# Feed-forward start-up and hand-over: reordered operand splits, spread rows and bank waits in the first Strassen-type pair, and residual rows reloaded one by one

A Trainium2 kernel in raw Bass, reviewed for correctness before it was run.

## The reference

~~~python
import jax, jax.numpy as jnp
from jax import lax
import numpy as np
D_MODEL = 1024
BATCH = 1
SEQ = 256
DEPTH = 1
DEC_BATCH = 1
DEC_SEQ = 1024
PAST_LEN = 256
GRID_W = 64
N_DIR = 2
HG_WIDTH = 512
HG_HEADS = 4
HG_DK = 128
HG_DV = HG_WIDTH // HG_HEADS
HG_CHUNK = 16
LRU_WIDTH = 512
LRU_BLOCKS = 8
LRU_BLOCK = LRU_WIDTH // LRU_BLOCKS
LRU_C = 8.0
CONV_W = 4
CONV_LEFT = 2
D_FF = 4 * D_MODEL
EPS = 1e-6
POS_BASE = 10000.0
HG_QF = N_DIR * HG_HEADS * HG_DK
SPLITS = (HG_QF, 2 * HG_QF, 2 * HG_QF + HG_WIDTH, 2 * HG_QF + 2 * HG_WIDTH,
          2 * HG_QF + 2 * HG_WIDTH + LRU_WIDTH)
IN_COLS = 2 * HG_QF + 2 * HG_WIDTH + 2 * LRU_WIDTH
MIX_WIDTH = HG_WIDTH + LRU_WIDTH
kernel_name = "hybrid_hgrn2_rglru_diffusion_step"
def rms_norm(x, gain):
    xf = x.astype(jnp.float32)
    y = xf * lax.rsqrt(jnp.mean(xf * xf, axis=-1, keepdims=True) + EPS)
    return (y * gain.astype(jnp.float32)).astype(x.dtype)
def grid_pos_embed(n_tok, dtype):
    rows = n_tok // GRID_W
    rr, cc = jnp.meshgrid(jnp.arange(rows), jnp.arange(GRID_W), indexing='ij')
    quarter = D_MODEL // 4
    omega = 1.0 / (POS_BASE ** (jnp.arange(quarter, dtype=jnp.float32) / quarter))
    def emb(pos):
        ang = pos.reshape(-1, 1).astype(jnp.float32) * omega
        return jnp.concatenate([jnp.sin(ang), jnp.cos(ang)], axis=-1)
    return jnp.concatenate([emb(rr), emb(cc)], axis=-1).astype(dtype)
def hgrn2_chunkwise(q, logf, v, s0):
    B, T, H, K = q.shape
    C = HG_CHUNK
    N = T // C
    k = -jnp.expm1(logf)
    qc, kc, vc, lf = [a.reshape(B, N, C, H, -1) for a in (q, k, v, logf)]
    b = jnp.cumsum(lf, axis=2)
    mask = jnp.tril(jnp.ones((C, C), dtype=bool))[None, None, :, :, None, None]
    rel = b[:, :, :, None] - b[:, :, None, :]
    decay = jnp.where(mask, jnp.exp(jnp.minimum(rel, 0.0)), 0.0)
    attn = jnp.einsum('bnthk,bnshk,bntshk->bnhts', qc, kc, decay)
    o_intra = jnp.einsum('bnhts,bnshv->bnthv', attn, vc)
    b_last = b[:, :, -1]
    k_dec = kc * jnp.exp(b_last[:, :, None] - b)
    d_state = jnp.einsum('bnshk,bnshv->bnhkv', k_dec, vc)
    chunk_decay = jnp.exp(b_last)
    def step(s, inp):
        dec, ds = inp
        return dec[..., None] * s + ds, s
    s_fin, s_in = lax.scan(step, s0, (jnp.moveaxis(chunk_decay, 1, 0),
                                      jnp.moveaxis(d_state, 1, 0)))
    s_in = jnp.moveaxis(s_in, 0, 1)
    o_inter = jnp.einsum('bnthk,bnhkv->bnthv', qc * jnp.exp(b), s_in)
    return (o_intra + o_inter).reshape(B, T, H, -1), s_fin
def block_diag(x, w, bias):
    xb = x.reshape(x.shape[0], x.shape[1], LRU_BLOCKS, LRU_BLOCK)
    return jnp.einsum('btnd,nde->btne', xb, w).reshape(x.shape) + bias
def rglru_scan(x, wa, ba, wx, bx, lam, h0):
    r = jax.nn.sigmoid(block_diag(x, wa, ba))
    i = jax.nn.sigmoid(block_diag(x, wx, bx))
    log_a = -LRU_C * r * jax.nn.softplus(-lam)
    a = jnp.exp(log_a)
    u = jnp.sqrt(-jnp.expm1(2.0 * log_a)) * (i * x)
    u = u.at[:, 0].add(a[:, 0] * h0)
    def comb(left, right):
        a1, b1 = left
        a2, b2 = right
        return a1 * a2, a2 * b1 + b2
    _, h = lax.associative_scan(comb, (a, u), axis=1)
    return h, h[:, -1]
def dwconv_centred(x, w, bias):
    T = x.shape[1]
    xp = jnp.pad(x, ((0, 0), (CONV_LEFT, CONV_W - 1 - CONV_LEFT), (0, 0)))
    out = bias
    for j in range(CONV_W):
        out = out + xp[:, j:j + T] * w[j]
    return out
def mixer(h, p, l, hg_s0, lru_s0):
    f32 = jnp.float32
    B, T, _ = h.shape
    proj = h @ p['w_in'][l]
    hq, hf, hi, hgate, lx, lg = jnp.split(proj, SPLITS, axis=-1)
    q = jax.nn.silu(hq.astype(f32)).reshape(B, T, N_DIR, HG_HEADS, HG_DK)
    lb = jnp.cumsum(jax.nn.softmax(p['hg_lb_logits'].astype(f32), axis=0), axis=0)[l]
    fz = hf.astype(f32).reshape(B, T, N_DIR, HG_HEADS, HG_DK)
    logf = jnp.log(lb + (1.0 - lb) * jax.nn.sigmoid(fz))
    v = hi.astype(f32).reshape(B, T, HG_HEADS, HG_DV)
    o_f, s_f = hgrn2_chunkwise(q[:, :, 0], logf[:, :, 0], v, hg_s0[:, 0])
    o_b, s_b = hgrn2_chunkwise(jnp.flip(q[:, :, 1], 1), jnp.flip(logf[:, :, 1], 1),
                               jnp.flip(v, 1), hg_s0[:, 1])
    o = o_f + jnp.flip(o_b, 1)
    o = rms_norm(o, p['hg_norm_gain'][l]) * jax.nn.silu(hgate.astype(f32)).reshape(B, T, HG_HEADS, HG_DV)
    hg_out = o.reshape(B, T, HG_WIDTH)
    xc = dwconv_centred(lx.astype(f32), p['conv_w'][l].astype(f32), p['conv_b'][l].astype(f32))
    h_f, e_f = rglru_scan(xc, p['lru_wa'][l, 0].astype(f32), p['lru_ba'][l, 0].astype(f32),
                          p['lru_wx'][l, 0].astype(f32), p['lru_bx'][l, 0].astype(f32),
                          p['lru_lambda'][l, 0].astype(f32), lru_s0[:, 0])
    h_b, e_b = rglru_scan(jnp.flip(xc, 1), p['lru_wa'][l, 1].astype(f32), p['lru_ba'][l, 1].astype(f32),
                          p['lru_wx'][l, 1].astype(f32), p['lru_bx'][l, 1].astype(f32),
                          p['lru_lambda'][l, 1].astype(f32), lru_s0[:, 1])
    lru_out = (h_f + jnp.flip(h_b, 1)) * jax.nn.gelu(lg.astype(f32))
    mix = jnp.concatenate([hg_out, lru_out], axis=-1).astype(h.dtype) @ p['w_out'][l]
    return mix, jnp.stack([s_f, s_b], axis=1), jnp.stack([e_f, e_b], axis=1)
def run_trunk(x, cond, p, hg_init, lru_init):
    hg_fin, lru_fin = [], []
    for l in range(DEPTH):
        m = (jax.nn.silu(cond.astype(jnp.float32)) @ p['w_ada'][l].astype(jnp.float32)
             + p['b_ada'][l].astype(jnp.float32))[:, None, :].astype(x.dtype)
        sh1, sc1, g1, sh2, sc2, g2 = jnp.split(m, 6, axis=-1)
        h = rms_norm(x, p['norm1_gain'][l]) * (1.0 + sc1) + sh1
        mix, s_hg, s_lru = mixer(h, p, l, hg_init[:, l].astype(jnp.float32),
                                 lru_init[:, l].astype(jnp.float32))
        x = x + g1 * mix
        h = rms_norm(x, p['norm2_gain'][l]) * (1.0 + sc2) + sh2
        ff = jnp.square(jax.nn.relu(h @ p['w_ff1'][l])) @ p['w_ff2'][l]
        x = x + g2 * ff
        hg_fin.append(s_hg)
        lru_fin.append(s_lru)
    y = rms_norm(x, p['final_gain'])
    return y, jnp.stack(hg_fin, axis=1), jnp.stack(lru_fin, axis=1)
def setup_inputs(seed: int = 0) -> dict:
    key = jax.random.key(seed)
    ks = jax.random.split(key, 26)
    def nrm(k, shape, s):
        return jax.random.normal(k, shape, jnp.float32) * s
    a8 = jax.random.uniform(ks[20], (DEPTH, N_DIR, LRU_WIDTH), jnp.float32, minval=0.9, maxval=0.999)
    a = a8 ** (1.0 / LRU_C)
    lam = jnp.log(a) - jnp.log1p(-a)
    return {
        'x_prompt': nrm(ks[0], (BATCH, SEQ, D_MODEL), 1.0),
        'x_sample': nrm(ks[1], (DEC_BATCH, DEC_SEQ, D_MODEL), 1.0),
        'c': nrm(ks[2], (DEC_BATCH, D_MODEL), 1.0),
        'state_hgrn': nrm(ks[3], (DEC_BATCH, DEPTH, N_DIR, HG_HEADS, HG_DK, HG_DV), 0.3),
        'state_rglru': nrm(ks[4], (DEC_BATCH, DEPTH, N_DIR, LRU_WIDTH), 0.5),
        'c_ctx': nrm(ks[5], (D_MODEL,), 1.0),
        'w_ada': nrm(ks[6], (DEPTH, D_MODEL, 6 * D_MODEL), 0.5 * D_MODEL ** -0.5),
        'b_ada': nrm(ks[7], (DEPTH, 6 * D_MODEL), 0.02),
        'norm1_gain': 1.0 + nrm(ks[8], (DEPTH, D_MODEL), 0.02),
        'norm2_gain': 1.0 + nrm(ks[9], (DEPTH, D_MODEL), 0.02),
        'w_in': nrm(ks[10], (DEPTH, D_MODEL, IN_COLS), D_MODEL ** -0.5),
        'hg_lb_logits': nrm(ks[11], (DEPTH + 1, N_DIR, HG_HEADS, HG_DK), 0.5),
        'hg_norm_gain': 1.0 + nrm(ks[12], (DEPTH, HG_HEADS, HG_DV), 0.02),
        'conv_w': nrm(ks[13], (DEPTH, CONV_W, LRU_WIDTH), CONV_W ** -0.5),
        'conv_b': nrm(ks[14], (DEPTH, LRU_WIDTH), 0.02),
        'lru_wa': nrm(ks[15], (DEPTH, N_DIR, LRU_BLOCKS, LRU_BLOCK, LRU_BLOCK), LRU_BLOCK ** -0.5),
        'lru_ba': nrm(ks[16], (DEPTH, N_DIR, LRU_WIDTH), 0.02),
        'lru_wx': nrm(ks[17], (DEPTH, N_DIR, LRU_BLOCKS, LRU_BLOCK, LRU_BLOCK), LRU_BLOCK ** -0.5),
        'lru_bx': nrm(ks[18], (DEPTH, N_DIR, LRU_WIDTH), 0.02),
        'lru_lambda': lam,
        'w_out': nrm(ks[21], (DEPTH, MIX_WIDTH, D_MODEL), MIX_WIDTH ** -0.5),
        'w_ff1': nrm(ks[22], (DEPTH, D_MODEL, D_FF), D_MODEL ** -0.5),
        'w_ff2': nrm(ks[23], (DEPTH, D_FF, D_MODEL), D_FF ** -0.5),
        'final_gain': 1.0 + nrm(ks[24], (D_MODEL,), 0.02),
    }
def reference(x_prompt, x_sample, c, state_hgrn, state_rglru, c_ctx, w_ada, b_ada,
              norm1_gain, norm2_gain, w_in, hg_lb_logits, hg_norm_gain, conv_w, conv_b,
              lru_wa, lru_ba, lru_wx, lru_bx, lru_lambda, w_out, w_ff1, w_ff2, final_gain):
    p = {'w_ada': w_ada, 'b_ada': b_ada, 'norm1_gain': norm1_gain, 'norm2_gain': norm2_gain,
         'w_in': w_in, 'hg_lb_logits': hg_lb_logits, 'hg_norm_gain': hg_norm_gain,
         'conv_w': conv_w, 'conv_b': conv_b, 'lru_wa': lru_wa, 'lru_ba': lru_ba,
         'lru_wx': lru_wx, 'lru_bx': lru_bx, 'lru_lambda': lru_lambda, 'w_out': w_out,
         'w_ff1': w_ff1, 'w_ff2': w_ff2, 'final_gain': final_gain}
    bp = x_prompt.shape[0]
    hg_zero = jnp.zeros((bp, DEPTH, N_DIR, HG_HEADS, HG_DK, HG_DV), jnp.float32)
    lru_zero = jnp.zeros((bp, DEPTH, N_DIR, LRU_WIDTH), jnp.float32)
    y_prompt, hg_ctx, lru_ctx = run_trunk(x_prompt, c_ctx[None, :], p, hg_zero, lru_zero)
    new_state_hgrn = hg_ctx.astype(x_prompt.dtype)
    new_state_rglru = lru_ctx.astype(x_prompt.dtype)
    xs = x_sample + grid_pos_embed(x_sample.shape[1], x_sample.dtype)[None]
    y_sample, _, _ = run_trunk(xs, c, p, state_hgrn, state_rglru)
    return (y_prompt, y_sample, new_state_hgrn, new_state_rglru)
_drawn_inputs = setup_inputs
def setup_inputs(seed=0):
    import zlib
    import numpy as np
    out = dict(_drawn_inputs(seed))
    spreads = {}
    factors = {'state_hgrn': 64.0,
     'state_rglru': 3.594,
     'norm1_gain': 3.32,
     'norm2_gain': 18.345,
     'hg_norm_gain': 23.437,
     'lru_ba': 21.96,
     'lru_bx': 8.0,
     'final_gain': 24.529}
    for name, (base, spread) in spreads.items():
        noise = np.random.default_rng([zlib.crc32(name.encode()), seed]).standard_normal(out[name].shape)
        drawn = base * np.exp(spread * noise) if base else spread * noise
        out[name] = __import__('jax').numpy.asarray(drawn.astype(out[name].dtype))
    for name, factor in factors.items():
        out[name] = (out[name] * factor).astype(out[name].dtype)
    return out
~~~

## The kernel before

This version passed the check below.

Parts that the change does not touch are left out, as marked.

~~~python
import concourse.bass as bass
from concourse import mybir
from contextlib import ExitStack
F32 = mybir.dt.float32
F32R = mybir.dt.float32r
I32 = mybir.dt.int32
ALU = mybir.AluOpType
ACT = mybir.ActivationFunctionType
P = 128
D_MODEL = 1024
CTX, LAT = 256, 1024
TOKENS = CTX + LAT
GRID_W = 64
KT = D_MODEL // P
IN_BLOCKS, FF_BLOCKS, ADA_BLOCKS = 32, 32, 48
HEADS, DIRS = 4, 2
CHUNKS = TOKENS // P
CTX_CHUNKS = CTX // P
EPS = 1e-6
LRU_C = 8.0
CONV_LEFT = 2
TOK_BLOCKS = ((0, 256), (256, 512), (768, 512))
SEGS = ((0, CTX, 0), (CTX, LAT, 1))
GROUPS = ((0, 2), (2, 4), (6, 4))
T_F0, T_F1, T_GATE, T_Q0, T_Q1, T_V, T_LX, T_LG = range(8)
PER_HEAD = 8
VEC = {}
# ... lines 28 to 32 left out
NVEC = _at
LEVELS = 7
MASKED = 5
MASKS = 1 + DIRS * MASKED
POS_COLS = 4 * (LAT // GRID_W) + 4 * GRID_W
KB = 1024
BASE = 16512
AREA = BASE + 3328
# ... lines 41 to 59 left out
REST = 2 * P
# ... lines 61 to 75 left out
def modulation_and_input(nc, g, a):
    ctx = ExitStack()
    with ctx:
        sem = lambda n: ctx.enter_context(nc.semaphore(n))
# ... lines 80 to 96 left out
        PAIRS_OF_BANKS = ((0, 1), (2, 3), (6, 7))
# ... lines 98 to 117 left out
        def _(act):
# ... lines 119 to 130 left out
            nc.scalar.activation(root[:, :], g.bank[5][:, 0:CHUNKS], ACT.Sqrt, bias=g.eps[:, 0:1],
                                 scale=1.0 / D_MODEL).then_inc(rooted, 1)
            for b, (t0, n) in enumerate(TOK_BLOCKS):
                act.wait_ge(spread, b + 1)
# ... lines 135 to 144 left out
        def _(pe):
# ... lines 146 to 173 left out
            for k in range(2):
                condition(k)
            pe.wait_ge(rstd_ready, 1)
            pe.wait_ge(moved, moves[CHUNKS])
            for b, (c0, kc) in enumerate(GROUPS):
# ... lines 179 to 190 left out
        def _(dve):
            nc.vector.memset(g.ones[:, :], 1.0).then_inc(g.constants_ready, 1)
            nc.vector.memset(g.eps[:, :], EPS).then_inc(setup, 1)
            nc.vector.memset(rows[:, :], 0.0).then_inc(zeroed, 1)
            nc.vector.memset(g.mod_rows[:, :], 0.0).then_inc(zeroed, 1)
            def move(c):
# ... lines 197 to 204 left out
                for r in range(2):
                    row = 2 * (c - CTX_CHUNKS) + r
                    nc.vector.tensor_tensor(
                        x[:, 0:4, c * P + r * GRID_W:c * P + (r + 1) * GRID_W],
                        low[:, :].rearrange("p (f t) -> p f t", f=4)[:, :, r * GRID_W:(r + 1) * GRID_W],
                        pos_r[:, :, row:row + 1].broadcast_to([P, 4, GRID_W]), ALU.add).then_inc(moved, 1)
                nc.vector.tensor_tensor(
                    x[:, 4:8, at_c].rearrange("p f (r c) -> p f r c", r=2),
                    high[:, :].rearrange("p (f r c) -> p f r c", f=4, r=2),
                    pos_c[:, :, :].unsqueeze(2).broadcast_to([P, 4, 2, GRID_W]), ALU.add).then_inc(moved, 1)
            def add_up(c):
                s = c % 2
# ... lines 217 to 231 left out
            dve.wait_ge(rooted, 1)
            nc.vector.reciprocal(rstd[:, :], root[:, :]).then_inc(rstd_ready, 1)
            dve.wait_ge(rows_turned, 1)
            modulation_add(nc, g, g.bank[6], 0, 0, 4).then_inc(mod_ready, 1)
# ... lines 236 to 243 left out
class Norm:
    PAIRS = KT // 2
# ... lines 246 to 263 left out
    def scalar_scale(self, act):
        nc, g = self.nc, self.g
        nc.scalar.activation(self.root[:, :], g.bank[5][:, 0:CHUNKS], ACT.Sqrt, bias=g.eps[:, 0:1],
                             scale=1.0 / D_MODEL).then_inc(self.rooted, 1)
        if self.source is not None:
            for s in range(2):
# ... lines 270 to 282 left out
    def tensor(self, pe):
        nc, g = self.nc, self.g
        pe.wait_ge(self.rstd_ready, 1)
        for b, (c0, kc) in enumerate(GROUPS):
            for c in range(kc):
# ... lines 288 to 291 left out
    def vector_scale(self, dve):
        nc, g = self.nc, self.g
        dve.wait_ge(self.rooted, 1)
        nc.vector.reciprocal(self.rstd[:, :], self.root[:, :]).then_inc(self.rstd_ready, 1)
        if self.source is not None:
            for s in range(2):
# ... lines 298 to 322 left out
    def first_products(self, pe, banks, signal):
# ... lines 324 to 326 left out
        for k in range(KT):
            self.wait_tile(pe, k)
            for s in range(2):
                for b, (t0, n) in enumerate(TOK_BLOCKS):
# ... lines 331 to 333 left out
                    if k == KT - 1:
                        last.then_inc(signal(s, b), 1)
def split_weights(nc, act, dve, i, s, ring):
    if act is not None:
        act.wait_ge(ring.raw_in[s], i * 16 + 16)
        if not first(i):
            act.wait_ge(ring.used[s], i)
        nc.scalar.activation(ring.hi[:, s, :], ring.raw[:, s, :], ACT.Copy).then_inc(ring.hi_ready[s], 1)
    if dve is not None:
        dve.wait_ge(ring.hi_ready[s], i + 1)
        nc.vector.tensor_tensor(ring.lo[:, s, :], ring.raw[:, s, :], ring.hi[:, s, :].bitcast(F32),
                                ALU.subtract).then_inc(ring.lo_ready[s], 1)
class Ring:
    def __init__(self, nc, name, kb, sem=None, raw_slots=2):
# ... lines 348 to 355 left out
SLOTS = 3 * PER_HEAD
LEAD = 4
(S_SELF, S_LEVELS, S_HALF32, S_HALF64, S_KEYS, S_ADD, S_ADD2, S_OUT, S_OUT2, S_SUM, S_SPREAD) = (
    0, 1, 6, 7, 8, 9, 10, 11, 12, 13, 14)
S_GATES = 15
S_TURN = S_LEVELS + 1
EARLY, LATE = (0, 1, 2, 4, 5, 6), (3, 7)
SPLIT_AT = {4: (0,), 5: (1, 2), 6: (3, 4), 7: (5,)}
S_EARLY = 8
OUT_UNITS = 3 * KT
S_HEAD_SPLIT = S_GATES + 1
S_LATE_WEIGHTS = S_GATES + 3
FIRST_BANKS = (0, 1, 3, 4, 5, 6)
MIX_BANKS = (3, 4, 5, 6, 7)
LATE_BANKS = (2, 4, 5, 6, 7)
STATE_ORDER = ((0, 0), (1, 0), (0, 1), (1, 2), (0, 2), (1, 1))
# ... lines 372 to 419 left out
STATE_STEPS = sum(len(state_steps(d, n)) - 1 for d, n in STATE_ORDER)
CONV_N = 7
SERIES = 8
SMALL_STEPS = 4 + 2 + 5 + (SERIES - 1) + 4
class FeedForward:
    H = TOKENS + 2
    AT = {0: 0, 1: CTX + 2}
    SHIFT = slice(CTX, CTX + 2)
    HALF = LAT // 2
    PAIRS = FF_BLOCKS // 2
    QUARTER = TOKENS // 4
    SUM_BANK, SPREAD_BANKS = 3, (4, 3)
    CTX_BANKS, PLAIN_BANKS = (6, 7), ((0, 1), (2, 5))
    BANK_OF = {1: 3, 6: 4, 5: 0, 7: 1, 2: 2, 3: 5, 4: 6}
    CTX_BANK = 7
    S1, S3, S2, S4 = range(4)
    SLOT_ORDER = (S2, S1, S3, S4)
    UNITS = 3 * KT
    UNIT_BANKS = (3, 4, 7, 0)
    TURN_BANKS = ((1, 2), (5, 6))
    PER = UNITS // 4
    RING = 8
    SIZES = (2,) + (4,) * 7 + (2,)
    LAST_BLOCKS = (1, 2, 0)
    def __init__(self, nc, g, a, sem):
# ... lines 445 to 451 left out
        self.t_raw, self.t_lo, self.t_hi = (list(t) for t in zip(*(
            both(f"t{i + 1}", half, kb(128 + 16 * i), kb(120 + 16 * i)) for i in range(3))))
        self.w = [both(f"up{q}", [P, 2, D_MODEL], kb(168 + 16 * q), kb(176 + 16 * q)) for q in range(2)]
        self.s_raw = at(nc, "s_raw", [P, 4, self.HALF], F32, kb(80))
        self.s_hi, self.s_lo = at(nc, "s_hi", [P, 4, self.HALF], F32R, kb(88)), at(nc, "s_lo", [P, 4, self.HALF], F32R, kb(96))
# ... lines 457 to 460 left out
        self.rstd_lat, self.rstd_ctx, self.bias = at(nc, "rstd_lat", [P, LAT], F32, kb(200)), g.mod_rows, g.cond_s
        self.x_sq = [at(nc, "x2_sq0", [P, TOKENS], F32, 147), at(nc, "x2_sq1", [P, TOKENS], F32, 162)]
        self.root, self.rstd = at(nc, "root2", [P, self.QUARTER], F32, 152.25), at(nc, "rstd2", [P, self.QUARTER], F32, 154.25)
        at_hid = lambda s: kb((120, 130)[s]) if s < 2 else 10 * (s - 2)
        at_w = lambda s: (kb(168), kb(176), kb(140), kb(148), kb(156), kb(184), kb(192), 60)[s]
        self.hid = [both(f"hid{s}", [P, TOKENS], at_hid(s), at_hid(s) + 5) for s in range(self.RING)]
        self.down = [both(f"down{s}", [P, D_MODEL], at_w(s), at_w(s) + 4) for s in range(self.RING)]
        self.x = g.x
        self.y = at(nc, "y_tok", [P, CHUNKS, D_MODEL], F32, 0)
        self.gain, self.squares = at(nc, "y_gain", [P, D_MODEL], F32, kb(200)), at(nc, "y_sq", [P, 2, D_MODEL // 2], F32, kb(120))
        self.sums, self.total = at(nc, "y_sums", [P, CHUNKS, 2], F32, kb(124)), at(nc, "y_total", [P, CHUNKS], F32, kb(124.5))
        self.y_root, self.y_rstd = at(nc, "y_root", [P, CHUNKS], F32, kb(125)), at(nc, "y_rstd", [P, CHUNKS], F32, kb(125.5))
# ... lines 473 to 475 left out
        self.sq_summed, self.w_hi, self.w_lo, self.rooted = own(
            "sq_summed", "w_hi", "w_lo", "rooted")
        self.inverted, self.spread, self.rstd_ready, self.xa = own(
            "inverted", "spread", "rstd_ready", "xa")
        self.x_spilled, self.t_made, self.t_hi_ready, self.t_ready, self.b12_free = own(
            "x_spilled", "t_made", "t_hi_ready", "t_ready", "b12_free")
        self.plain_full, self.ctx_full, self.bias_ready, self.ctx_read, self.ctx_relu = own(
            "plain_full", "ctx_full", "bias_ready", "ctx_read", "ctx_relu")
        self.s_made, self.s_hi_ready, self.s_ready, self.p1_copied, self.u4_made = own(
            "s_made", "s_hi_ready", "s_ready", "p1_copied", "u4_made")
        self.u2_made, self.u3_made, self.full1, self.full2 = own(
            "u2_made", "u3_made", "full1", "full2")
        self.full3, self.full4, self.full5, self.full6, self.full7 = own(
            "full3", "full4", "full5", "full6", "full7")
        self.gain_in, self.hid_hi_ready, self.hid_lo_ready, self.down_hi_ready, self.down_lo_ready = own(
            "gain_in", "hid_hi_ready", "hid_lo_ready", "down_hi_ready", "down_lo_ready")
        self.turned, self.y_squared, self.totalled, self.y_rooted, self.y_ready = own(
            "turned", "y_squared", "totalled", "y_rooted", "y_ready")
        self.y_scaled, self.y_stored = own(
            "y_scaled", "y_stored")
        self.w_in = [sem(f"w_in{q}") for q in range(2)]
        four = lambda n: {b: sem(f"{n}{b}") for b in (11, 12, 21, 22)}
        self.read, self.scaled, self.relu, self.made, self.stored = (
            four(n) for n in ("read", "scaled", "relu", "made", "stored"))
        self.ctx_made, self.ctx_stored = sem("ctx_made"), sem("ctx_stored")
        ring = lambda n: [sem(f"{n}{s}") for s in range(self.RING)]
        self.hid_in, self.down_in, self.x_back = ring("hid_in"), ring("down_in"), [sem(f"x_back{i}") for i in range(3)]
        self.unit_full, self.unit_added = ([sem(f"{n}{u}") for u in range(4)] for n in ("unit_full", "unit_added"))
    def columns(self, t, k, t0, n):
        col = t0 if t0 < CTX else t0 + 2
        return t[:, k, col:col + n]
    def right(self, i):
        a, b, first_half, last_half = slice(0, 4), slice(4, 8), slice(CTX + 2, CTX + 2 + self.HALF), slice(CTX + 2 + self.HALF, self.H)
        rows, cols = {1: (a, first_half), 2: (b, first_half), 3: (b, last_half), 4: (a, last_half)}.get(i, (None, None))
        if rows is not None:
            return self.h_hi[:, rows, cols], self.h_lo[:, rows, cols]
        return {5: (self.t_hi[0], self.t_lo[0]), 6: (self.t_hi[1], self.t_lo[1]), 7: (self.t_hi[2], self.t_lo[2])}[i]
    def left(self, i, q):
        lo, hi = self.w[q][1], self.w[q][2]
# ... lines 515 to 521 left out
    def sync_first(self, sp, late_full, late_added):
# ... lines 523 to 528 left out
        sp.wait_ge(late_added, OUT_UNITS)
        sp.dma_start(g.x_scratch, g.x[:, :, :].rearrange("p k t -> p (k t)")).then_inc(self.x_spilled, 16)
    def scalar_row(self, act, m):
        nc, g = self.nc, self.g
# ... lines 533 to 542 left out
    def vector_row(self, dve, m):
# ... lines 544 to 553 left out
        if m == 2:
            self.weights_lo(dve, 0, 0)
    def square_sums(self, pe, m):
        nc, g = self.nc, self.g
# ... lines 558 to 563 left out
    def weights_hi(self, act, p, q):
        act.wait_ge(self.w_in[q], 16 * p + 32 - 16 * q)
        for s in range(2):
            self.nc.scalar.activation(self.w[q][2][:, s, :], self.w[q][0][:, s, :], ACT.Copy).then_inc(self.w_hi, 1)
    def weights_lo(self, dve, p, q):
        raw, lo, hi = self.w[q]
        for s in range(2):
            dve.wait_ge(self.w_hi, 2 * p + s + 1)
            self.nc.vector.tensor_tensor(lo[:, s, :], raw[:, s, :], hi[:, s, :].bitcast(F32), ALU.subtract
                                         ).then_inc(self.w_lo, 1)
    def sums_of_weights(self, dve, p, q):
        nc, raw = self.nc, self.w[q][0]
        a11, a12, a21, a22 = (raw[:, s, c:c + self.HALF] for s in range(2) for c in (0, self.HALF))
        made = 4 * (p - 1)
        dve.wait_ge(self.w_in[q], 16 * p + 32 - 16 * q)
        if not first(p - 1):
            dve.wait_ge(self.s_ready, made)
        s = lambda i: self.s_raw[:, i, :]
        nc.vector.tensor_tensor(s(self.S1), a21, a22, ALU.add).then_inc(self.s_made, 1)
# ... lines 583 to 587 left out
        dve.wait_ge(self.s_made, made + 4)
    def sum_hi(self, act, p, i):
        s = self.SLOT_ORDER[i]
        act.wait_ge(self.s_made, 4 * (p - 1) + s + 1)
# ... lines 592 to 594 left out
    def sum_lo(self, dve, p, i):
        s = self.SLOT_ORDER[i]
        dve.wait_ge(self.s_hi_ready, 4 * (p - 1) + i + 1)
        self.nc.vector.tensor_tensor(self.s_lo[:, s, :], self.s_raw[:, s, :], self.s_hi[:, s, :].bitcast(F32), ALU.subtract
                                     ).then_inc(self.s_ready, 1)
    def context_product(self, pe, p, q, s):
        pe.wait_ge(self.ctx_read, 2 * p + s)
# ... lines 602 to 616 left out
    def plain_pair(self, pe, late_added):
# ... lines 618 to 630 left out
        for k in range(KT):
# ... lines 632 to 636 left out
                last = latent(1, k)
                if k < KT // 2:
                    last.then_inc(self.b12_free, 1)
                for s in range(2):
                    self.context_step(0, s, k, self.CTX_BANKS[s])
            else:
                for s in range(2):
                    self.context_step(0, s, k, self.CTX_BANKS[s]).then_inc(self.ctx_full, 1)
                for s in range(2):
                    latent(s, k)
            if k in (0, 1):
                self.square_sums(pe, KT - 2 + k)
            if k in (3, 4):
                for j in (0, 1) if k == 3 else (2, 3):
                    pe.wait_ge(self.inverted, 1)
                    if j >= 2:
                        pe.wait_ge(self.rstd_ready, j)
                    nc.tensor.matmul(g.bank[self.SPREAD_BANKS[j % 2]][:, 0:self.QUARTER],
                                     g.ident[:, 32 * j:32 * j + 1].broadcast_to([P, P]), self.rstd[:, :],
                                     start=True, stop=True).then_inc(self.spread, 1)
    def product_pair(self, pe, p, q):
        after_plain = first(p - 1)
        summed = 4 * (p - 1)
        pe.wait_ge(self.w_lo, 2 * p + 2)
        self.context_product(pe, p, q, 0)
        if after_plain:
            pe.wait_ge(self.rstd_ready, 5)
            pe.wait_ge(self.t_ready, 3)
        else:
            pe.wait_ge(self.p1_copied, p - 1)
            pe.wait_ge(self.u2_made, p - 1)
        self.product(1, q).then_inc(self.full1, 1)
        pe.wait_ge(self.s_ready, summed + 1)
        self.product(6, q).then_inc(self.full6, 1)
        pe.wait_ge(self.s_ready, summed + 2)
        if after_plain:
            pe.wait_ge(self.read[11], 1)
        else:
            pe.wait_ge(self.read[22], p)
        self.product(5, q).then_inc(self.full5, 1)
        self.context_product(pe, p, q, 1)
        pe.wait_ge(self.s_ready, summed + 3)
        if after_plain:
            pe.wait_ge(self.read[12], 1)
        else:
            pe.wait_ge(self.u3_made, p - 1)
        self.product(7, q).then_inc(self.full7, 1)
        if after_plain:
            pe.wait_ge(self.read[21], 1)
        else:
            pe.wait_ge(self.read[11], p)
        self.product(2, q).then_inc(self.full2, 1)
        pe.wait_ge(self.s_ready, summed + 4)
        if after_plain:
            pe.wait_ge(self.read[22], 1)
        else:
            pe.wait_ge(self.read[12], p)
        self.product(3, q).then_inc(self.full3, 1)
        if after_plain:
            pe.wait_ge(self.t_ready, 4)
        else:
            pe.wait_ge(self.read[21], p)
# ... lines 699 to 714 left out
    def context_bias(self, act, p, q, s, bank):
        if s == 0 and not first(p) and not first(p - 1):
            act.wait_ge(self.made[21], p - 1)
        act.wait_ge(self.ctx_full, 2 * p + s + 1)
# ... lines 719 to 731 left out
    def relu_after(self, act, n, p, q):
# ... lines 733 to 736 left out
        self.nc.scalar.activation(self.c[n][:, :], self.c[n][:, :], ACT.Square).then_inc(self.made[n], 1)
    def store_context(self, sp, p):
        sp.wait_ge(self.ctx_made, p + 1)
        sp.dma_start(self.g.hidden[ds(p * 2, 2), :, 0:CTX].rearrange("a p n -> p a n"), self.c_ctx[:, :, :]
# ... lines 741 to 746 left out
    def vector_pair(self, dve, p, q, last=False):
# ... lines 748 to 751 left out
        if not last:
            self.sums_of_weights(dve, p + 1, 1 - q)
            self.weights_lo(dve, p + 1, 1 - q)
        dve.wait_ge(self.full6, p)
        dve.wait_ge(self.p1_copied, p)
# ... lines 757 to 788 left out
    def scalar_pair(self, act, p, q, last=False):
# ... lines 790 to 802 left out
        if not last:
            self.sum_hi(act, p + 1, 0)
            self.sum_hi(act, p + 1, 1)
        self.context_bias(act, p, q, 1, self.CTX_BANK)
        self.context_relu(act, p, q, 1)
        if not last:
            self.sum_hi(act, p + 1, 2)
        self.relu_square(act, 22, p, q)
        if last:
# ... lines 812 to 815 left out
        if not last:
            self.sum_hi(act, p + 1, 3)
    def sync_pair(self, sp, p, q, last=False):
        a = self.a
# ... lines 820 to 823 left out
                sp.wait_ge(self.full4, p - 1)
            for s in range(2):
                sp.dma_start(self.w[1 - q][0][:, s, :], a["w_ff1"][ds(p * 2 + 2 + s), :, :].rearrange("a p n -> p (a n)")
                             ).then_inc(self.w_in[1 - q], 16)
        if first(p - 1):
            self.store_context(sp, 0)
            for n in (11, 12, 22):
                self.store_block(sp, n, 0)
        if last:
            sp.wait_ge(self.full4, p - 1)
            for f in range(2):
                self.load_down(sp, f, f)
        self.store_block(sp, 21, p - 1)
        self.store_context(sp, p)
        if last:
            sp.wait_ge(self.full5, p)
            for n in (11, 12, 21, 22):
                sp.wait_ge(self.stored[n], 16)
            sp.wait_ge(self.ctx_stored, 16)
            for f in range(2):
                self.load_hidden(sp, f, f)
            sp.wait_ge(self.s_ready, 4 * p)
            self.load_x(sp, 0)
            sp.wait_ge(self.full7, p)
            for f, slot, turn in self.tiles(0, True)[:3]:
                self.load_down(sp, f, slot)
        for n in (22, 11):
            self.store_block(sp, n, p)
        if last:
            sp.wait_ge(self.full3, p)
            self.load_x(sp, 1)
        self.store_block(sp, 12, p)
    def load_x(self, sp, i):
        rows = ((0, 2), (2, 4), (4, KT))[i]
        sp.dma_start(self.x[:, rows[0]:rows[1], :].rearrange("p k t -> p (k t)"),
                     self.g.x_scratch[:, rows[0] * TOKENS:rows[1] * TOKENS]).then_inc(self.x_back[i], 16)
    def load_hidden(self, sp, f, slot):
        sp.dma_start(self.hid[slot][0][:, :], self.g.hidden[ds(f), :, :].rearrange("a p n -> p (a n)")
                     ).then_inc(self.hid_in[slot], 16)
    def load_down(self, sp, f, slot):
        sp.dma_start(self.down[slot][0][:, :], self.a["w_ff2"][ds(f), :, :].rearrange("a p n -> p (a n)")
                     ).then_inc(self.down_in[slot], 16)
    def hidden_hi(self, act, tile):
        f, slot, turn = tile
        act.wait_ge(self.hid_in[slot], 16 * turn + 16)
        self.nc.scalar.activation(self.hid[slot][2][:, :], self.hid[slot][0][:, :], ACT.Copy).then_inc(self.hid_hi_ready, 1)
    def down_hi(self, act, tile):
        f, slot, turn = tile
        act.wait_ge(self.down_in[slot], 16 * turn + 16)
        self.nc.scalar.activation(self.down[slot][2][:, :], self.down[slot][0][:, :], ACT.Copy).then_inc(self.down_hi_ready, 1)
    def hidden_lo(self, dve, tile):
# ... lines 875 to 887 left out
    FIRST_TILES, LAST_TILES = ((0, 0, 0), (1, 1, 0)), ((30, 6, 3), (31, 7, 3))
# ... lines 889 to 909 left out
    def y_order(self):
        return [c for b in self.LAST_BLOCKS for c in self.chunks_of(b)]
    def turn_after(self, i):
        return KT + 2 * i + 1 if i < 4 else 2 * KT + 2 * (i - 4) + 1 if i < 8 else self.UNITS - 1
    def y_banks(self, i):
        pairs = self.TURN_BANKS if i < 8 else ((3, 4), (7, 0))
        return [self.g.bank[b] for b in pairs[i % 2]]
    def sync(self, sp):
        a, y = self.a, self.y
        last = self.PAIRS - 1
        self.over_pairs(sp, lambda p, q, end=False: self.sync_pair(sp, p, q, end))
        self.store_block(sp, 21, last)
        sp.dma_start(self.gain[:, :], a["final_gain"].broadcast_to([P, D_MODEL])).then_inc(self.gain_in, 16)
        for n in (11, 12, 21, 22):
            sp.wait_ge(self.stored[n], 16 * self.PAIRS)
        sp.wait_ge(self.ctx_stored, 16 * self.PAIRS)
        self.load_x(sp, 2)
        def group(g, tiles, following):
            if first(g):
                sp.wait_ge(self.full4, last)
            else:
                sp.wait_ge(self.unit_full[3], g * self.PER)
            for i, (f, slot, turn) in enumerate(following):
                self.load_hidden(sp, f, slot)
                if not (first(g) and i < 3):
                    self.load_down(sp, f, slot)
        self.over_groups(sp, group)
        for i, c in enumerate(self.y_order()):
            t = c * P
            sp.wait_ge(self.y_scaled, 2 * i + 2)
            sp.dma_start(a["y_prompt"][t:t + P, :] if t < CTX else a["y_sample"][t - CTX:t - CTX + P, :], y[:, c, :]
                         ).then_inc(self.y_stored, 16)
        sp.wait_ge(self.y_stored, 16 * CHUNKS)
    def scalar(self, act):
        nc, g = self.nc, self.g
        for t, t0 in ((self.t_raw[0], CTX), (self.t_raw[2], CTX + self.HALF)):
            if t0 != CTX:
                act.wait_ge(self.sq_summed, KT)
                nc.scalar.activation(self.root[:, :], g.bank[self.SUM_BANK][:, 0:self.QUARTER], ACT.Sqrt, bias=g.eps[:, 0:1],
                                     scale=1.0 / D_MODEL).then_inc(self.rooted, 1)
            for j in range(KT // 2):
                nc.scalar.activation(t[:, j, :], g.x[:, j, t0:t0 + self.HALF], ACT.Copy, scale=g.amp2[:, j, 1:2]
                                     ).then_inc(self.xa, 1)
        for j in range(4):
            act.wait_ge(self.spread, j + 1)
            bank = g.bank[self.SPREAD_BANKS[j % 2]]
            t0 = j * self.QUARTER - CTX
            if j == 0:
                nc.scalar.activation(self.rstd_ctx[:, :], bank[:, 0:CTX], ACT.Copy).then_inc(self.rstd_ready, 1)
            skip = CTX if j == 0 else 0
            nc.scalar.activation(self.rstd_lat[:, t0 + skip:t0 + self.QUARTER], bank[:, skip:self.QUARTER], ACT.Copy
                                 ).then_inc(self.rstd_ready, 1)
        def combination_hi(i, made):
            act.wait_ge(self.t_made, made)
            raw, hi = ((self.t_raw[i - 1], self.t_hi[i - 1]) if i < 4 else
                       (self.h_raw[:, 0:4, CTX + 2 + self.HALF:], self.right(4)[0]))
            nc.scalar.activation(hi[:, :, :], raw[:, :, :], ACT.Copy).then_inc(self.t_hi_ready, 1)
        combination_hi(1, 4)
        combination_hi(3, 8)
        self.weights_hi(act, 1, 1)
        combination_hi(2, 12)
        combination_hi(4, 16)
        act.wait_ge(self.x_spilled, 16)
        self.sum_hi(act, 1, 0)
        for s in range(2):
            self.context_bias(act, 0, 0, s, self.CTX_BANKS[s])
        for s in range(2):
            self.context_relu(act, 0, 0, s)
        for n in (11, 12, 21, 22):
            act.wait_ge(self.read[n], 1)
            self.relu_after(act, n, 0, 0)
        for i in (1, 2, 3):
            self.sum_hi(act, 1, i)
        self.over_pairs(act, lambda p, q, end=False: self.scalar_pair(act, p, q, end))
        self.relu_square(act, 21, self.PAIRS - 1, 1)
        def group(n, tiles, following):
            early = 3 if first(n) else 0
            for tile in following[:early]:
                self.down_hi(act, tile)
            for i, tile in enumerate(following):
                self.hidden_hi(act, tile)
                if i >= early:
                    self.down_hi(act, tile)
        self.over_groups(act, group)
        for i in range(CHUNKS):
# ... lines 995 to 1001 left out
            nc.scalar.activation(self.y_root[:, i:i + 1], self.total[:, i:i + 1], ACT.Sqrt, bias=g.eps[:, 0:1],
                                 scale=1.0 / D_MODEL).then_inc(self.y_rooted, 1)
    def tensor(self, pe, late_added):
        nc, g = self.nc, self.g
# ... lines 1006 to 1011 left out
        def group(n, tiles, following, last=False, between=lambda u: None):
            for u in range(self.UNITS):
                m, b = self.place(u, last)
                t0, tn = TOK_BLOCKS[b]
                if not (first(n) and u < 4):
                    pe.wait_ge(self.unit_added[u % 4], n * self.PER + u // 4)
                cols = slice(m * P, (m + 1) * P)
# ... lines 1019 to 1046 left out
    def vector(self, dve):
# ... lines 1048 to 1050 left out
        def make(out, k, i, minus):
            t0 = CTX + i * self.HALF
            nc.vector.scalar_tensor_tensor(out, g.x[:, k, t0:t0 + self.HALF], g.amp2[:, k, 1:2], minus, ALU.mult, ALU.subtract
                                           ).then_inc(self.t_made, 1)
        def combination_lo(i, at_hi):
            dve.wait_ge(self.t_hi_ready, at_hi)
            raw, lo, hi = ((self.t_raw[i - 1], self.t_lo[i - 1], self.t_hi[i - 1]) if i < 4 else
                           (t4, self.right(4)[1], self.right(4)[0]))
            nc.vector.tensor_tensor(lo[:, :, :], raw[:, :, :], hi[:, :, :].bitcast(F32), ALU.subtract).then_inc(self.t_ready, 1)
        rows = range(KT // 2)
        for j in rows:
            dve.wait_ge(self.xa, j + 1)
            make(t1[:, j, :], j, 1, t1[:, j, :])
        dve.wait_ge(self.rooted, 1)
        nc.vector.reciprocal(self.rstd[:, :], self.root[:, :]).then_inc(self.inverted, 1)
        for j in rows:
            dve.wait_ge(self.xa, KT // 2 + j + 1)
            make(t3[:, j, :], j + 4, 1, t3[:, j, :])
        for j in rows:
            dve.wait_ge(self.t_made, j + 1)
            make(t2[:, j, :], j + 4, 1, t1[:, j, :])
        dve.wait_ge(self.t_made, 12)
        combination_lo(1, 1)
        combination_lo(3, 2)
        for j in rows:
            dve.wait_ge(self.b12_free, j + 1)
            make(t4[:, j, :], j + 4, 0, t2[:, j, :])
        dve.wait_ge(self.t_made, 16)
        dve.wait_ge(self.x_spilled, 16)
        self.sums_of_weights(dve, 1, 1)
        self.weights_lo(dve, 1, 1)
        combination_lo(2, 3)
        self.sum_lo(dve, 1, 0)
        dve.wait_ge(self.rstd_ready, 5)
        for s in range(2):
            self.scale_context(dve, 0, s, self.CTX_BANKS[s])
        combination_lo(4, 4)
        for i, (n, b) in enumerate(zip((11, 12, 21, 22), sum(self.PLAIN_BANKS, ()))):
            dve.wait_ge(self.plain_full, i + 1)
            nc.vector.tensor_tensor(self.c[n][:, :], g.bank[b][:, :], self.rstd_of(n), ALU.mult).then_inc(self.read[n], 1)
        for i in (1, 2, 3):
            self.sum_lo(dve, 1, i)
        self.over_pairs(dve, lambda p, q, end=False: self.vector_pair(dve, p, q, end))
        self.finish_block(dve, 21, 4, self.PAIRS - 1, self.c[21])
        def add(n, u, last=False):
            m, b = self.place(u, last)
            t0, tn = TOK_BLOCKS[b]
            if first(n) and b == 0 and m in (0, 2, 4):
                dve.wait_ge(self.x_back[m // 2], 16)
            dve.wait_ge(self.unit_full[u % 4], n * self.PER + u // 4 + 1)
            xs = self.x[:, m, t0:t0 + tn]
            nc.vector.scalar_tensor_tensor(xs, self.unit_bank(u)[:, 0:tn], g.m(40 + m, int(b > 0)), xs, ALU.mult, ALU.add
                                           ).then_inc(self.unit_added[u % 4], 1)
        def group(n, tiles, following):
            hidden_at, down_at = ((13, 15, 17, 19), (3, 6, 9, 21)) if first(n) else ((3, 8, 13, 18), (5, 10, 15, 20))
            for u in range(self.UNITS):
                add(n, u)
                for i, tile in enumerate(following):
                    if u == hidden_at[i]:
                        self.hidden_lo(dve, tile)
                    if u == down_at[i]:
# ... lines 1112 to 1118 left out
        def scale(i):
            if i == 0:
                dve.wait_ge(self.gain_in, 16)
            dve.wait_ge(self.y_rooted, i + 1)
            nc.vector.reciprocal(self.y_rstd[:, i:i + 1], self.y_root[:, i:i + 1]).then_inc(self.y_ready, 1)
            dve.wait_ge(self.y_ready, i + 1)
            for half in range(2):
                part = slice(half * D_MODEL // 2, (half + 1) * D_MODEL // 2)
                nc.vector.scalar_tensor_tensor(self.y[:, order[i], part], self.y_banks(i)[half][:, :], self.y_rstd[:, i:i + 1],
                                               self.gain[:, part], ALU.mult, ALU.mult).then_inc(self.y_scaled, 1)
        for u in range(self.UNITS):
            add(len(self.SIZES) - 1, u, True)
# ... lines 1131 to 1172 left out
def projections_and_mixers(nc, g, a):
    ctx = ExitStack()
    with ctx:
        ctx.enter_context(nc.cleanup_on_exit())
        sem = lambda n: nc.alloc_semaphore("mx_" + n)
        two = lambda n: [sem(f"{n}{s}") for s in range(2)]
        buf = lambda n, shape, kb, dt=F32: at(nc, "mx_" + n, shape, dt, kb)
        row = [P, TOKENS]
        norm = Norm(nc, g, sem, "norm1_", g.x_first, lambda k, c: g.amp1[:, ds(k), c], lambda k, c: g.m(k, c),
                    g.in_ring)
# ... lines 1183 to 1247 left out
        QK_N = 2 + LEVELS * DIRS * 2
# ... lines 1249 to 1276 left out
        def _(sp):
# ... lines 1278 to 1354 left out
            def out(step):
# ... lines 1356 to 1362 left out
                if step == LEAD + 2:
                    sp.wait_ge(conditioned, IN_BLOCKS)
                    for s in range(2):
                        sp.wait_ge(stored[s], IN_BLOCKS // 2 * 16)
                    sp.dma_start(g.x[:, 0, :], g.x_scratch[:, 0:TOKENS]).then_inc(x_in[0], 16)
                    sp.dma_start(g.x[:, 1:KT, :].rearrange("p k t -> p (k t)"), g.x_scratch[:, TOKENS:KT * TOKENS]
                                 ).then_inc(x_in[1], 16)
# ... lines 1370 to 1381 left out
            sp.dma_start(masks[:, :, :], a["masks"]).then_inc(const_in, 16)
            sp.dma_start(g.x_scratch, g.x_first[:, :, :].rearrange("p k t -> p (k t)")).then_inc(spilled, 16)
            turns(sp, project, mix, out)
            sp.wait_ge(tile_done, HEADS)
# ... lines 1386 to 1539 left out
        def _(pe):
# ... lines 1541 to 1600 left out
            def mix(h, step):
# ... lines 1602 to 1675 left out
                if step == S_SPREAD:
                    pe.wait_ge(rstd_ready, h + 1)
                    for n, (c0, kc) in enumerate(GROUPS):
                        bk.wait_free(pe, h, ("spread", n))
# ... lines 1680 to 1715 left out
        def _(dve):
# ... lines 1717 to 1810 left out
            def mix(h, step):
# ... lines 1812 to 1843 left out
                if step == S_SUM:
                    bk.wait_read(dve, h, ("sum",))
                    nc.vector.reciprocal(rstd[:, :], root[:, :]).then_inc(rstd_ready, 1)
                if step == S_SPREAD:
                    dve.wait_ge(gate_ready, h + 1)
# ... lines 1849 to 1934 left out
def rest_of_projection_and_feed_forward(nc, g, a, late):
    ctx = ExitStack()
    with ctx:
        sem = lambda n: ctx.enter_context(nc.semaphore("ff_" + n))
# ... lines 1939 to 1980 left out
def backbone_step(nc, a):
# ... lines 1982 to 2002 left out
    g.proj = nc.dram_tensor("proj", [IN_BLOCKS, P, TOKENS], F32, kind="Internal").ap()
    g.mix_out = nc.dram_tensor("mix_out", [KT, P, TOKENS], F32, kind="Internal").ap()
    g.hidden = nc.dram_tensor("hidden", [FF_BLOCKS, P, TOKENS], F32, kind="Internal").ap()
    g.x_scratch = nc.dram_tensor("x_scratch", [P, KT * TOKENS], F32, kind="Internal").ap()
# ... lines 2007 to 2011 left out
    with ctx:
        g.constants_ready = ctx.enter_context(nc.semaphore("constants_ready"))
        g.bank = [ctx.enter_context(nc.psum_tensor(f"bank{b}", [P, 512], F32)) for b in range(8)]
        sem = lambda n: ctx.enter_context(nc.semaphore(n))
# ... lines 2016 to 2036 left out
def kernel(**inputs):
# ... lines 2038 to 2063 left out
    a = {n[3:]: nc.dram_tensor(n, x.shape, mybir.dt.from_np(x.dtype), kind="ExternalInput").ap()
         for n, x in arrays.items()}
    outs = {"y_prompt": (CTX, D_MODEL), "y_sample": (LAT, D_MODEL), "new_hgrn": (DIRS, HEADS, P, P), "new_lru": (P, 8)}
    for n, shape in outs.items():
        a[n] = nc.dram_tensor("out_" + n, shape, F32, kind="ExternalOutput").ap()
# ... lines 2069 to 2073 left out
~~~

## The change

The change shortens the stalls at both ends of the feed-forward phase. At the start, the weight sums and the first combinations are split earlier. The last two spread rows move to step 6, and each product waits only for the combination it multiplies. At the end, the residual is reloaded one row at a time under eight semaphores, as soon as each row's memory is free, and the final gain is loaded behind the first group's tiles.

~~~diff
--- before.py
+++ after.py
@@ -498,9 +498,9 @@
         self.read, self.scaled, self.relu, self.made, self.stored = (
             four(n) for n in ("read", "scaled", "relu", "made", "stored"))
         self.ctx_made, self.ctx_stored = sem("ctx_made"), sem("ctx_stored")
         ring = lambda n: [sem(f"{n}{s}") for s in range(self.RING)]
-        self.hid_in, self.down_in, self.x_back = ring("hid_in"), ring("down_in"), [sem(f"x_back{i}") for i in range(3)]
+        self.hid_in, self.down_in, self.x_back = ring("hid_in"), ring("down_in"), [sem(f"x_back{i}") for i in range(KT)]
         self.unit_full, self.unit_added = ([sem(f"{n}{u}") for u in range(4)] for n in ("unit_full", "unit_added"))
     def columns(self, t, k, t0, n):
         col = t0 if t0 < CTX else t0 + 2
         return t[:, k, col:col + n]
@@ -645,9 +645,9 @@
                 for s in range(2):
                     latent(s, k)
             if k in (0, 1):
                 self.square_sums(pe, KT - 2 + k)
-            if k in (3, 4):
+            if k in (3, 6):
                 for j in (0, 1) if k == 3 else (2, 3):
                     pe.wait_ge(self.inverted, 1)
                     if j >= 2:
                         pe.wait_ge(self.rstd_ready, j)
@@ -660,14 +660,15 @@
         pe.wait_ge(self.w_lo, 2 * p + 2)
         self.context_product(pe, p, q, 0)
         if after_plain:
             pe.wait_ge(self.rstd_ready, 5)
-            pe.wait_ge(self.t_ready, 3)
         else:
             pe.wait_ge(self.p1_copied, p - 1)
             pe.wait_ge(self.u2_made, p - 1)
         self.product(1, q).then_inc(self.full1, 1)
         pe.wait_ge(self.s_ready, summed + 1)
+        if after_plain:
+            pe.wait_ge(self.t_ready, 2)
         self.product(6, q).then_inc(self.full6, 1)
         pe.wait_ge(self.s_ready, summed + 2)
         if after_plain:
             pe.wait_ge(self.read[11], 1)
@@ -676,8 +677,9 @@
         self.product(5, q).then_inc(self.full5, 1)
         self.context_product(pe, p, q, 1)
         pe.wait_ge(self.s_ready, summed + 3)
         if after_plain:
+            pe.wait_ge(self.t_ready, 3)
             pe.wait_ge(self.read[12], 1)
         else:
             pe.wait_ge(self.u3_made, p - 1)
         self.product(7, q).then_inc(self.full7, 1)
@@ -832,32 +834,33 @@
         if last:
             sp.wait_ge(self.full4, p - 1)
             for f in range(2):
                 self.load_down(sp, f, f)
+            sp.wait_ge(self.s_ready, 4 * p)
+            self.load_x(sp, 0)
         self.store_block(sp, 21, p - 1)
-        self.store_context(sp, p)
         if last:
             sp.wait_ge(self.full5, p)
             for n in (11, 12, 21, 22):
                 sp.wait_ge(self.stored[n], 16)
             sp.wait_ge(self.ctx_stored, 16)
             for f in range(2):
                 self.load_hidden(sp, f, f)
-            sp.wait_ge(self.s_ready, 4 * p)
-            self.load_x(sp, 0)
+            self.load_x(sp, 1)
+        self.store_context(sp, p)
+        if last:
             sp.wait_ge(self.full7, p)
             for f, slot, turn in self.tiles(0, True)[:3]:
                 self.load_down(sp, f, slot)
         for n in (22, 11):
             self.store_block(sp, n, p)
         if last:
             sp.wait_ge(self.full3, p)
-            self.load_x(sp, 1)
+            for k in (2, 3):
+                self.load_x(sp, k)
         self.store_block(sp, 12, p)
     def load_x(self, sp, i):
-        rows = ((0, 2), (2, 4), (4, KT))[i]
-        sp.dma_start(self.x[:, rows[0]:rows[1], :].rearrange("p k t -> p (k t)"),
-                     self.g.x_scratch[:, rows[0] * TOKENS:rows[1] * TOKENS]).then_inc(self.x_back[i], 16)
+        sp.dma_start(self.x[:, i, :], self.g.x_scratch[:, i * TOKENS:(i + 1) * TOKENS]).then_inc(self.x_back[i], 16)
     def load_hidden(self, sp, f, slot):
         sp.dma_start(self.hid[slot][0][:, :], self.g.hidden[ds(f), :, :].rearrange("a p n -> p (a n)")
                      ).then_inc(self.hid_in[slot], 16)
     def load_down(self, sp, f, slot):
@@ -918,13 +921,13 @@
         a, y = self.a, self.y
         last = self.PAIRS - 1
         self.over_pairs(sp, lambda p, q, end=False: self.sync_pair(sp, p, q, end))
         self.store_block(sp, 21, last)
-        sp.dma_start(self.gain[:, :], a["final_gain"].broadcast_to([P, D_MODEL])).then_inc(self.gain_in, 16)
         for n in (11, 12, 21, 22):
             sp.wait_ge(self.stored[n], 16 * self.PAIRS)
         sp.wait_ge(self.ctx_stored, 16 * self.PAIRS)
-        self.load_x(sp, 2)
+        for k in range(4, KT):
+            self.load_x(sp, k)
         def group(g, tiles, following):
             if first(g):
                 sp.wait_ge(self.full4, last)
             else:
@@ -932,8 +935,10 @@
             for i, (f, slot, turn) in enumerate(following):
                 self.load_hidden(sp, f, slot)
                 if not (first(g) and i < 3):
                     self.load_down(sp, f, slot)
+            if first(g):
+                sp.dma_start(self.gain[:, :], a["final_gain"].broadcast_to([P, D_MODEL])).then_inc(self.gain_in, 16)
         self.over_groups(sp, group)
         for i, c in enumerate(self.y_order()):
             t = c * P
             sp.wait_ge(self.y_scaled, 2 * i + 2)
@@ -949,9 +954,9 @@
                                      scale=1.0 / D_MODEL).then_inc(self.rooted, 1)
             for j in range(KT // 2):
                 nc.scalar.activation(t[:, j, :], g.x[:, j, t0:t0 + self.HALF], ACT.Copy, scale=g.amp2[:, j, 1:2]
                                      ).then_inc(self.xa, 1)
-        for j in range(4):
+        def spread_rows(j):
             act.wait_ge(self.spread, j + 1)
             bank = g.bank[self.SPREAD_BANKS[j % 2]]
             t0 = j * self.QUARTER - CTX
             if j == 0:
@@ -964,23 +969,26 @@
             raw, hi = ((self.t_raw[i - 1], self.t_hi[i - 1]) if i < 4 else
                        (self.h_raw[:, 0:4, CTX + 2 + self.HALF:], self.right(4)[0]))
             nc.scalar.activation(hi[:, :, :], raw[:, :, :], ACT.Copy).then_inc(self.t_hi_ready, 1)
         combination_hi(1, 4)
-        combination_hi(3, 8)
         self.weights_hi(act, 1, 1)
+        spread_rows(0)
+        spread_rows(1)
         combination_hi(2, 12)
-        combination_hi(4, 16)
         act.wait_ge(self.x_spilled, 16)
-        self.sum_hi(act, 1, 0)
+        for i in range(4):
+            self.sum_hi(act, 1, i)
+        spread_rows(2)
+        spread_rows(3)
+        combination_hi(3, 12)
         for s in range(2):
             self.context_bias(act, 0, 0, s, self.CTX_BANKS[s])
+        combination_hi(4, 16)
         for s in range(2):
             self.context_relu(act, 0, 0, s)
         for n in (11, 12, 21, 22):
             act.wait_ge(self.read[n], 1)
             self.relu_after(act, n, 0, 0)
-        for i in (1, 2, 3):
-            self.sum_hi(act, 1, i)
         self.over_pairs(act, lambda p, q, end=False: self.scalar_pair(act, p, q, end))
         self.relu_square(act, 21, self.PAIRS - 1, 1)
         def group(n, tiles, following):
             early = 3 if first(n) else 0
@@ -1068,36 +1076,36 @@
             make(t3[:, j, :], j + 4, 1, t3[:, j, :])
         for j in rows:
             dve.wait_ge(self.t_made, j + 1)
             make(t2[:, j, :], j + 4, 1, t1[:, j, :])
+        combination_lo(1, 1)
         dve.wait_ge(self.t_made, 12)
-        combination_lo(1, 1)
-        combination_lo(3, 2)
+        dve.wait_ge(self.x_spilled, 16)
+        self.sums_of_weights(dve, 1, 1)
+        self.weights_lo(dve, 1, 1)
         for j in rows:
             dve.wait_ge(self.b12_free, j + 1)
             make(t4[:, j, :], j + 4, 0, t2[:, j, :])
-        dve.wait_ge(self.t_made, 16)
-        dve.wait_ge(self.x_spilled, 16)
-        self.sums_of_weights(dve, 1, 1)
-        self.weights_lo(dve, 1, 1)
-        combination_lo(2, 3)
+        combination_lo(2, 2)
         self.sum_lo(dve, 1, 0)
-        dve.wait_ge(self.rstd_ready, 5)
+        dve.wait_ge(self.rstd_ready, 1)
         for s in range(2):
             self.scale_context(dve, 0, s, self.CTX_BANKS[s])
-        combination_lo(4, 4)
+        combination_lo(3, 3)
+        dve.wait_ge(self.rstd_ready, 5)
         for i, (n, b) in enumerate(zip((11, 12, 21, 22), sum(self.PLAIN_BANKS, ()))):
             dve.wait_ge(self.plain_full, i + 1)
             nc.vector.tensor_tensor(self.c[n][:, :], g.bank[b][:, :], self.rstd_of(n), ALU.mult).then_inc(self.read[n], 1)
         for i in (1, 2, 3):
             self.sum_lo(dve, 1, i)
+        combination_lo(4, 4)
         self.over_pairs(dve, lambda p, q, end=False: self.vector_pair(dve, p, q, end))
         self.finish_block(dve, 21, 4, self.PAIRS - 1, self.c[21])
         def add(n, u, last=False):
             m, b = self.place(u, last)
             t0, tn = TOK_BLOCKS[b]
-            if first(n) and b == 0 and m in (0, 2, 4):
-                dve.wait_ge(self.x_back[m // 2], 16)
+            if first(n) and b == 0:
+                dve.wait_ge(self.x_back[m], 16)
             dve.wait_ge(self.unit_full[u % 4], n * self.PER + u // 4 + 1)
             xs = self.x[:, m, t0:t0 + tn]
             nc.vector.scalar_tensor_tensor(xs, self.unit_bank(u)[:, 0:tn], g.m(40 + m, int(b > 0)), xs, ALU.mult, ALU.add
                                            ).then_inc(self.unit_added[u % 4], 1)
~~~

## The check

The check is the build for the chip, then a run in the instruction-level simulator with its race detector on. The run must end, and the outputs must be finite and agree with the reference within bounds. The ways it can end:

A. it passes
B. a data race: two accesses to the same memory (SBUF, PSUM or DRAM) that nothing orders, a PSUM bank conflict among them
C. a semaphore race: a wait that different increments can meet, or an increment or clear that is not ordered with a wait and can change what the wait sees
D. deadlock or hang: instructions wait on each other for ever, whether the build finds the cycle, the simulator stops, or the run times out
E. NaN or inf turns up in an output or on the way
F. wrong values: finite, but they differ from the reference by more than the check allows
G. a read of memory that was never written or still holds another tile's data, or an access out of bounds
H. the build refuses the kernel: no space, an operand or instruction that the hardware rules do not allow, or a check of the builder such as low-precision accumulation
I. the chip stops the program with an error

## The review, before the run

**Vector order around the combinations (least trusted).** `both(...)` takes two addresses for three tensors. Since `lo = raw - hi` still needs `raw`, `lo` must share `raw`'s bytes, so `combination_lo(i)` overwrites `t_raw` in place.

- T1: the four `make(t2[:, j, :], j + 4, 1, t1[:, j, :])` read t1. The old code then ran `dve.wait_ge(self.t_made, 12)` before `combination_lo(1, 1)`. Now `combination_lo(1, 1)` stands above that wait. Its only wait is `t_hi_ready` 1, which ScalarE raises after `t_made` 4. Nothing shows that makes 9 to 12 have finished reading t1.
- T2: the t4 makes read t2 and bring `t_made` to 16. The wait for 16 is gone, and `combination_lo(2, 2)` waits for `t_hi_ready` 2, which needs only `t_made` 12.
- x row 4: by the shown offsets, x appears to occupy about 80 to 120 KB. `s_lo` sits at 96 to 104, so slot S2 is 100 to 102. Make 13 reads `g.x[:, 4, 256:768]`, about 101 to 103. `sum_lo(dve, 1, 0)` writes S2 with no wait on `t_made` in between.

All three are write-after-read on one engine, ordered only by issue. Elsewhere the kernel guards exactly this case. `sums_of_weights` waits for its own `s_ready` before rewriting `s_raw`, and for `s_made, made + 4` before the in-place `weights_lo`. `context_bias` appears to wait for `made[21]` for the same reason. The Trainium skill's VectorE page says the drain between Vector instructions is no visibility fence for read-after-write; it does not settle this direction. If the detector wants a completion between the accesses, this is a race. If it credits in-order issue, the values are right.

**Counts.** ScalarE now makes the hi parts in order 1, 2, 3, 4, and VectorE waits 1, 2, 3, 4. `t_ready` follows the same order: product 6 (T2) waits 2, product 5 (T1) follows it, product 7 (T3) waits 3, product 4 waits 4. All match.

**Spread rows.** Row 0 raises `rstd_ready` twice, so the totals are 2, 3, 4, 5. PE at k = 6 waits 2 before reusing bank 4 and 3 before reusing bank 3. `scale_context` needs only `rstd_ctx`, the first increment. `rstd2` (154.25 KB) lies under `t_hi[2]` (about 152 to 160), but `combination_hi(3, 12)` follows `spread_rows(3)`, hence all four reads. Safe.

**Earlier `sum_hi`.** `s_hi` covers x rows 1 to 3. Their readers end by `t_made` 12 and `x_spilled`, both waited on before `sums_of_weights`, and ScalarE then waits on `s_made`. Safe.

**Deadlock.** `weights_hi(act, 1, 1)` precedes VectorE's need for `w_hi` 4. PE reaches k = 6 without later Vector work. `combination_hi(4, 16)` needs only the t4 makes, which need `b12_free` from k = 0 to 3. No cycle. On SP, `s_ready` 60 comes from pair 14's vector work and does not need the stores queued behind it. `full5` precedes `ctx_made`, so delaying `store_context` is safe.

**Residual rows.** Row 0 (80 to 85) covers only `s_raw`, finished at `s_ready` 4p. Row 1 reaches `s_hi` S1 and waits for `full5`. Rows 2 and 3 wait for `full3`. Rows 4 to 7 wait for every store. Each row has its own `x_back`, and `add` waits for it at b == 0. Safe.

**Gain.** It overlays `rstd_lat`, and is now loaded later on the same queue, behind `full4` and all stores. Safe.

**Build and numerics.** Five more semaphores are needed; the visible list is below the 256 on the core, of which some are reserved. Shapes and arithmetic are unchanged, and each row copy is contiguous.

A 0.36, B 0.54, C 0.01, D 0.03, E 0.01, F 0.02, G 0.01, H 0.01, I 0.01

Forecast: B

## The result

The version failed with a data race.

~~~text
RaceCondition: Single-core race (core 0)
WRITE(t1_lo_8044) without proper synchronization with prior op READ(t1_raw_8043) which is DVE instruction #673, but this WRITE is only synchronized with DVE instructions through #667.
Prior Instruction I-12448 : DVE TensorScalarPtr wait:S[ff_t_made]>=1 out=[dt.float32@t2_raw_8046_set:[[2048, 128], [1, 512]]] in=[dt.float32@x_60_set+5888:[[10240, 128], [1, 512]], dt.float32@amp2_57_set+9:[[16, 128], [1, 1]], dt.float32@t1_raw_8043_set:[[2048, 128], [1, 512]]] op0=AluOpType.mult reverse0=False op1=AluOpType.subtract reverse1=False apply_transpose=False is_tensor_scalar_addr=False is_scalar_tensor_tensor=True is_tensor_tensor_scan=False negate_second_output=False  update:S[ff_t_made]++1
Current Instruction I-12456 : DVE TensorTensor wait:S[ff_t_hi_ready]>=1 out=[dt.float32r@t1_lo_8044_set:[[2048, 128], [1, 2048]]] in=[dt.float32@t1_raw_8043_set:[[2048, 128], [1, 2048]], dt.float32@t1_hi_8045_set:[[2048, 128], [1, 2048]]] op=AluOpType.subtract  update:S[ff_t_ready]++1
~~~

## The repair

A later version passed the same check. Against the failing version:

~~~diff
--- before.py
+++ after.py
@@ -1071,26 +1071,27 @@
             make(t1[:, j, :], j, 1, t1[:, j, :])
         dve.wait_ge(self.rooted, 1)
         nc.vector.reciprocal(self.rstd[:, :], self.root[:, :]).then_inc(self.inverted, 1)
         for j in rows:
             dve.wait_ge(self.xa, KT // 2 + j + 1)
             make(t3[:, j, :], j + 4, 1, t3[:, j, :])
         for j in rows:
             dve.wait_ge(self.t_made, j + 1)
             make(t2[:, j, :], j + 4, 1, t1[:, j, :])
+        dve.wait_ge(self.t_made, 12)
         combination_lo(1, 1)
-        dve.wait_ge(self.t_made, 12)
         dve.wait_ge(self.x_spilled, 16)
         self.sums_of_weights(dve, 1, 1)
         self.weights_lo(dve, 1, 1)
         for j in rows:
             dve.wait_ge(self.b12_free, j + 1)
             make(t4[:, j, :], j + 4, 0, t2[:, j, :])
+        dve.wait_ge(self.t_made, 16)
         combination_lo(2, 2)
         self.sum_lo(dve, 1, 0)
         dve.wait_ge(self.rstd_ready, 1)
         for s in range(2):
             self.scale_context(dve, 0, s, self.CTX_BANKS[s])
         combination_lo(3, 3)
         dve.wait_ge(self.rstd_ready, 5)
         for i, (n, b) in enumerate(zip((11, 12, 21, 22), sum(self.PLAIN_BANKS, ()))):
             dve.wait_ge(self.plain_full, i + 1)
~~~

## Which parts matter

Each of these was run through the same check:

- only the part of the repair at lines 1080 to 1081 (from `combination_lo(1, 1)`) of the failing version: failed with a data race, as before
- only the part of the repair at lines 1088 to 1088 (from `combination_lo(2, 2)`) of the failing version: failed with a data race, as before

## Why

**The fault.** Two in-place splits on VectorE lost the waits that ordered them after the reads of the same bytes. The tool names the first.

`combination_lo(1, 1)` writes `t1_lo`. The tool sets that write against a read of `t1_raw`, so the two tensors share bytes. The readers left unordered are the four instructions `make(t2[:, j, :], j + 4, 1, t1[:, j, :])`. The old code put `dve.wait_ge(self.t_made, 12)` between them and the split. The change moved `combination_lo(1, 1)` above that wait.

**The tool's pair.** The prior instruction reads `x_60_set+5888`. A row of x holds 1280 values, and 5888 = 4·1280 + 768, which is row 4 at `CTX + self.HALF`. Its scale is at `amp2_57_set+9`, and 4·2 + 1 = 9. It reads `t1_raw` at offset 0 and carries `wait:S[ff_t_made]>=1`. It is therefore the t2 make with j = 0, the ninth increment of `t_made`.

**Why #667.** The split waits only for `ff_t_hi_ready` >= 1. ScalarE raises that in `combination_hi(1, 4)`, after `t_made` 4, which marks the last t1 make.

Waits appear inside instructions in the message, so assume they take no number of their own. Counting back from #673, #669 to #672 are the t3 makes, #668 is the reciprocal and #667 is the t1 make with j = 3. That is exactly how far the split is "synchronized". The waits in the t2 loop ask for at most `t_made` 4 and add nothing.

**The second fault.** The change also dropped `dve.wait_ge(self.t_made, 16)`. The t4 makes read t2 through `t2[:, j, :]`. `combination_lo(2, 2)` then waits for `t_hi_ready` 2, which ScalarE raises after `combination_hi(2, 12)`. That covers 12 makes, while the t4 makes are 13 to 16. The t tensors come from one `both(...)` expression, so `t2_lo` very likely shares `t2_raw`'s bytes as t1's do.

If x starts at 80 KB, as the review inferred (its address is not printed), `sum_lo(dve, 1, 0)` may also overwrite part of x row 4 that make 13 reads.

**The repair.** It moves the wait for 12 above `combination_lo(1, 1)`. There it still precedes `sums_of_weights`, so removing it from its later place loses nothing. It also puts the wait for 16 back before `combination_lo(2, 2)`, which is before `sum_lo` too.

The runs of parts decide. With only the move, a data race remained. With only the wait for 16, a data race remained. Both are needed, and the repair holds nothing unrelated. The repaired version keeps the rest of the change as it was and passes.

The waits cure the fault in the checker's terms: they put a completion of each read before the overwrite and hide nothing from the detector.

**Not settled.** The messages of the two partial runs are not printed. After the move alone, the remaining race could be the t2 pair, the x row 4 pair or both. In VectorE's order the t2 split comes first.

## On a chip

Nothing shown settles whether a chip would go wrong. The Trainium skill's VectorE page measures stale data for an unguarded read-after-write on one engine, while this is a write after a read. The engine's queue is strictly in order, and the split starts writing at row 0 while the latest make reads row 3, so harm looks unlikely, but no page measures this direction.

## The review in hindsight

The forecast was right, and the first place the review examined is the one the tool named. The deciding step was to follow `t_hi_ready` 1 back to `t_made` 4 and conclude "Nothing shows that makes 9 to 12 have finished reading t1." The inference that `lo` shares `raw`'s bytes, drawn from `both(...)` taking two addresses, is confirmed by the message for t1.

It also listed the t2 pair and the x row 4 pair under the missing wait for 16. The run of the first part alone shows that a race remains there, but not whether it is one of the two or both.

One question stayed open: whether the detector credits in-order issue on one engine. That left A at 0.36. The kernel's own waits on semaphores raised by the same engine, such as `dve.wait_ge(self.s_made, made + 4)`, were cited as evidence that it does not, and the result agrees.

## What to carry to other kernels

When instructions are reordered on one engine, list for each in-place write every earlier reader of those bytes, and find the wait or explicit drain that covers each reader. Of the waiting engine's own earlier instructions, a wait on another engine's semaphore covers only those that the other engine's waits had covered, directly or through further engines: here `t_hi_ready` 1 stood for `t_made` 4 and not for twelve makes. Here the race detector did not count issue order on VectorE as ordering. When one lost wait is found, look for others in the same change, since here either fix alone still failed.
